# A change to a kernel

A Trainium2 kernel in raw Bass. Each change is traced through the code before it is run; then its result is given, and at the end why.

## The inputs

From the reference program:

~~~python
D_MODEL = 1024
BATCH = 1
SEQ = 512
DEPTH = 2
N_A = DEPTH // 2
N_B = DEPTH - N_A
N_HEADS = 16
HEAD_DIM = D_MODEL // N_HEADS
CONV_W = 31
FFN_DIM = 2816
FFN_CONV_W = 3
PLE_DIM = 256
Q_BLOCK = 128
LN_EPS = 1e-5
DN_ALPHA = (2.0 * DEPTH) ** 0.25
DN_BETA = (8.0 * DEPTH) ** -0.25
DEPTH_2 = 1
HEAD_DIM_2 = 64
ROPE_DIM = HEAD_DIM_2 // 4
ROPE_THETA = 500000.0
DIFF_HEADS = 4
DIFF_V_DIM = 2 * HEAD_DIM_2
NSA_HEADS = 8
NSA_KV_HEADS = 2
NSA_GROUP = NSA_HEADS // NSA_KV_HEADS
N_BRANCH = 3
CMP_BLOCK = 32
CMP_STRIDE = 16
CMP_HIDDEN = 4 * HEAD_DIM_2
SEL_BLOCK = 64
SEL_TOP_N = 16
WINDOW = 512
D_FF = 2816
SEL_Q_CHUNK = 64
MIX_WIDTH = DIFF_HEADS * DIFF_V_DIM + NSA_HEADS * HEAD_DIM_2
IN_SIZES = (DIFF_HEADS * 2 * HEAD_DIM_2, DIFF_HEADS * 2 * HEAD_DIM_2, DIFF_HEADS * DIFF_V_DIM,
            NSA_HEADS * HEAD_DIM_2) + (NSA_KV_HEADS * HEAD_DIM_2,) * 6 + (NSA_HEADS * N_BRANCH,)
IN_WIDTH = sum(IN_SIZES)
EPS = 1e-6
NEG_INF = -1e30
FORCE_SCORE = 1e9
def setup_inputs(seed=0):
    out = dict(first_inputs(seed))
    for name, value in second_inputs(seed + 1).items():
        if name != "x":
            out[name + "_2"] = value
    return out
def setup_inputs(seed=0):
    import zlib
    import numpy as np
    out = dict(_drawn_inputs(seed))
    spreads = {}
    factors = {'a_pw1_b': 4.302,
     'a_ln_g': 4.801,
     'a_ln_b': 4.452,
     'ffn_conv_b': 6.452,
     'lambda_k2_2': 40.875,
     'cmp_pe_k_2': 25.554,
     'a_pw2_b': 3.458}
    for name, (base, spread) in spreads.items():
        noise = np.random.default_rng([zlib.crc32(name.encode()), seed]).standard_normal(out[name].shape)
        drawn = base * np.exp(spread * noise) if base else spread * noise
        out[name] = jnp.asarray(drawn.astype(out[name].dtype))
    for name, factor in factors.items():
        out[name] = (out[name] * factor).astype(out[name].dtype)
    return out
~~~

## The kernel

This version passes the check below. Parts that the changes do not touch are left out, as marked.

~~~python
from contextlib import ExitStack
import concourse.bass as bass
from concourse import mybir
F32 = mybir.dt.float32
F32R = mybir.dt.float32r
BF16 = mybir.dt.bfloat16
ACT = mybir.ActivationFunctionType
ALU = mybir.AluOpType
AX_X = mybir.AxisListType.X
P = 128
S = 512
D = 1024
KT = D // P
# ... lines 14 to 18 left out
DVE_TAPS = CONV_W - PE_TAPS - POOL_TAPS
FINISH_AT = 10
FCONV_W = 3
QT = S // P
# ... lines 23 to 25 left out
ALPHA = 4.0 ** 0.25
# ... lines 27 to 44 left out
CHUNK = {}
NCHUNKS = 0
for _n, _k in COUNTS:
    CHUNK[_n] = NCHUNKS
# ... lines 49 to 61 left out
ROWS = ["pw2_b", "mix_g0", "mix_b0", "ffn_g0", "ffn_b0", "mix_g1", "mix_b1", "ffn_g1", "ffn_b1", "ff1_post", "mix_post",
# ... lines 63 to 83 left out
def item_bank(i):
    if i < 2:
        return 4 + i
    return (7, 6, 0)[i % 3] if i < 10 else (6, 7)[i % 2]
# ... lines 88 to 102 left out
def build_block(nc, ws, xT, xN, pT, params, consts, rope, w1, rows, out):
    with ExitStack() as ctx:
        def sb(name, shape, dt=F32):
            return ctx.enter_context(nc.sbuf_tensor(name, shape, dt))
        def sem(name):
            return ctx.enter_context(nc.semaphore(name))
        def overlay(specs):
            with ExitStack() as sub:
                return [sub.enter_context(nc.sbuf_tensor(n, s, d)) for n, s, d in specs]
# ... lines 112 to 114 left out
        xr = sb("xr", [P, QT, D])
        xH = sb("xH", [P, KT, S], F32R)
        xL = sb("xL", [P, KT, S], F32R)
        tmp = sb("tmp", [P, 10, S])
        b_row = sb("b_row", [P, D])
        par = sb("par", [P, NPAR])
        con = sb("con", [P, NCON])
        bcon = sb("bcon", [P, 3 * P], BF16)
        tri = sb("tri", [P, 2, P], F32R)
        rstd, vturn0 = b_row[:, 0:S], b_row[:, S:D]
        st = sb("st", [P, 288])
# ... lines 126 to 132 stand in the diff
        gpad, gH, gL, diagH, diagL, prods, pool_sum, dwH, dwL = overlay([
            ("gpad", [P, 2, GP], F32), ("gH", [P, 2, GP], F32R),
# ... lines 135 to 142 left out
        _, proj, pf, pH, pL = overlay([("pgap", [P, 14848], F32), ("proj", [P, QT, D], F32), ("pf", [P, 2, S], F32),
# ... lines 144 to 153 left out
        flat = tmp[:].rearrange("p a b -> p (a b)")
        prob = flat[:, 0:2 * SCORE_COLS].rearrange("p (m c) -> p m c", m=2)
        pre = flat[:, 2560:3584].rearrange("p (a b) -> p a b", a=2)
        rot = flat[:, 3584:4096]
# ... lines 158 to 165 stand in the diff
            return par[:, bass.ds(PCOL[name] + n, w)]
        def cc(name, w=P):
            return con[:, CCOL[name]:CCOL[name] + w]
        identB, maskSB, maskCB = bcon[:, 0:P], bcon[:, P:2 * P], bcon[:, 2 * P:3 * P]
# ... lines 170 to 176 left out
        x_high = sem("x_high")
        x_ready = sem("x_ready")
# ... lines 179 to 187 left out
        block_done = sem("block_done")
        block_taken = sem("block_taken")
        row_loaded = {n: sem(f"row_{n}") for n in ROWS}
        row_halved = sem("row_halved")
        neg_mean = sem("neg_mean")
        post_sum = sem("post_sum")
# ... lines 194 to 204 stand in the diff
        glu_pad = sem("glu_pad")
        glu_banks_free = sem("glu_banks_free")
# ... lines 207 to 222 left out
        ple_added = sem("ple_added")
# ... lines 224 to 300 left out
        FULL = {n: i for i, n in enumerate(["pw2", "down0", "wo", "down1", "down2", "wout", "down3"])}
        LN_OF = {n: i for i, n in enumerate(["pw2", "down0", "wo", "down1"])}
# ... lines 303 to 309 stand in the diff
        def figure(name, q, k):
            return stat[:, FULL[name] % 2, q, k:k + 1]
        block = ctx.enter_context(nc.Block())
        def fp(ap):
            return ap.bitcast(F32)
        @block.sync
        def _(sp_e):
# ... lines 317 to 375 left out
        def _(pe):
# ... lines 377 to 387 left out
            def first_pair(b0, b1, c):
                pe.wait_ge(low_ready, c + 2)
                for k in range(KT):
                    pe.wait_ge(x_ready, XV["in"] + k + 1)
                    cols = slice(k * P, k * P + P)
                    for i, b in enumerate((b0, b1)):
                        mm = three(b, ((c + i) % SLOTS, cols), xH[:, k, :], xL[:, k, :], k == 0, k == KT - 1)
                        if k == KT - 1:
                            mm.then_inc(chunk_done, 1)
            def by_tokens(bank, slot, half, rh, rl, start, stop):
                w = slice(half * S, half * S + S)
# ... lines 399 to 425 stand in the diff
                                       xL[:, k, HALF[h]], k == 0, k == KT - 1)
                            if h == 1 and k == KT - 1:
                                mm.then_inc(chunk_done, 1)
            def full_product(name, nk, rH, rL, ready, ready_base, banks_free):
                c0 = CHUNK[name]
                def one_k(k, first=False):
                    pe.wait_ge(low_ready, c0 + k + 1)
                    pe.wait_ge(ready, ready_base + k + 1)
# ... lines 434 to 470 left out
            def ffn(inst, xname):
# ... lines 472 to 475 left out
                if inst < 2:
                    pe.wait_ge(ple_sig, 8 * inst + 6)
                    tile_product(ps[4][:], c0, c0 % SLOTS)
# ... lines 479 to 487 stand in the diff
                        pe.wait_ge(h_made, t * 2 + (24 * inst + j + 1))
                        gate_and_up(j, t * 4 + (c0 + 2 * j))
                def banks_free(n):
                    if n == 0:
                        pe.wait_ge(h_made, 24 * inst + 24)
# ... lines 493 to 502 left out
            def ple(layer, xname):
                c0 = CHUNK[f"ple{layer}"]
                full = FULL[("pw2", "wo")[layer]]
                pe.wait_ge(p_ready, layer + 1)
                pe.wait_ge(low_ready, c0 + 2)
                for q in range(2):
# ... lines 509 to 522 stand in the diff
                    for q in qs:
                        t = slice(q * P, q * P + P)
                        for half in range(2):
                            mm = by_tokens(ps[2 * q + half], c % SLOTS, half, xH[:, k, t], xL[:, k, t], k == 0, last)
                            if last and (q, half) != (QT - 1, 1):
                                mm.then_inc(gate_done, 1)
                    return mm
                pe.wait_ge(proj_kept, QT * layer + QT)
# ... lines 531 to 537 stand in the diff
                for k in range(2, KT):
                    pe.wait_ge(x_ready, XV[xname] + KT + k + 1)
# ... lines 540 to 545 left out
            def conv_taps(n):
# ... lines 547 to 550 left out
                bank = ps[4 + j][:]
# ... lines 552 to 616 left out
            def pair(p, j, more, first=False):
# ... lines 618 to 633 left out
                if not more:
                    keep_warm(7, 10)
# ... lines 636 to 643 stand in the diff
                pair(p, p % 2, p < KT - 1, first=p == 0)
            pe.wait_ge(a_ready, 6 * KT)
# ... lines 646 to 784 left out
            def weigh_pair(i):
                j, branch = (i - DIFF_HEADS) // 2, (i - DIFF_HEADS) % 2
                v, bank = (vsN, vwN)[branch], ps[sum_bank(j)]
# ... lines 788 to 799 left out
                for g in range(2):
                    r = slice(DH * g, DH * g + DH)
                    pe.matmul(bank[r, 0:P], v[:, 0, r], turned_block(g, 0, 0), start=False, stop=False,
                              skip_group_check=True)
            def weigh_compressed(j):
                pe.wait_ge(pct_ready, j // 2 + 1)
                r = slice(DH * (j % 2), DH * (j % 2) + DH)
# ... lines 807 to 813 stand in the diff
                pe.matmul(ps[3 + i], cc("swap"), kcvc[:, i, :], start=True, stop=True).then_inc(swapped, 1)
# ... lines 815 to 870 left out
        def _(act):
# ... lines 872 to 876 left out
            def high_after(c, t=0):
                act.wait_ge(chunk_done, t * SLOTS + (c + 1))
                high(c + LEAD, t)
# ... lines 880 to 921 left out
            def load_row(name, to):
                act.dma_start(to, rows[ROWS.index(name)]).then_inc(row_loaded[name], 16)
            steps = [0]
            def inverse_std(name, q, total, to, eps):
                act.activation(figure(name, q, 9), figure(name, q, total), ACT.Ln, scale=1.0 / D,
                               bias=cc("eps", 2)[:, eps:eps + 1]).then_inc(stat_step, 1)
                steps[0] += 1
                act.wait_ge(stat_step, steps[0])
                ins = act.activation(figure(name, q, to), figure(name, q, 9), ACT.Exp, scale=-0.5)
# ... lines 931 to 949 stand in the diff
                else:
                    act.wait_ge(chunk_done, CHUNK[name] + dict(COUNTS)[name])
                act.activation(squares[:], banks[:, 2 * q:2 * q + 2, :].rearrange("p a b -> p (a b)"), ACT.Square,
                               accum_out=figure(name, q, 3)).then_inc(post_sum, 1)
                act.wait_ge(post_sum, QT * FULL[name] + q + 1)
                inverse_std(name, q, 3, 4, 1)
                act.sem_inc(post_std, 1)
# ... lines 957 to 988 stand in the diff
                def keep(q):
                    if q < QT - 1:
                        act.wait_ge(proj_done, (QT - 1) * layer + q + 1)
                    else:
# ... lines 993 to 1016 stand in the diff
                        act.wait_ge(gate_done, 7 * layer + b + 1)
                    else:
                        act.wait_ge(chunk_done, c0 + KT + 2)
                    act.activation(gates[:, b // 2, (b % 2) * S:(b % 2) * S + S], ps[b], ACT.Sigmoid).then_inc(ple_sig, 1)
                high_after(c0 + KT + 1)
            def p_parts(layer):
                act.wait_ge(p_loaded, 16 * layer + 16)
                for k in range(2):
                    act.activation(pH[:, k, :], pf[:, k, :], ACT.Copy).then_inc(p_high, 1)
            def ffn(inst):
# ... lines 1027 to 1030 left out
                with act.Fori(0, FT // 2) as t:
                    for j in range(2):
                        f = t * 2 + j
                        high_after(c0 + 2 * j, t)
                        if inst < 2:
                            act.wait_ge(h_made, t * 2 + (24 * inst + j + 1))
                            act.activation(tmp[:, j, :], ps[4 + 2 * j][:], ACT.Identity,
                                           scale=pc(f"fcw{inst}", f * FCONV_W + 2), bias=pc(f"fcb{inst}", f))\
# ... lines 1039 to 1052 left out
            for n in range(KT):
# ... lines 1054 to 1069 left out
                for i in range(POOL_TAPS):
                    tap = PE_TAPS + i
                    act.activation(prods[:, i, :], gpad[:, j, tap:tap + S], ACT.Copy, scale=pc("dw_w", n * CONV_W + tap))\
                        .then_inc(prod_ready, 1)
            act.preload_act_table_set("natural_log_exp_and_others")
# ... lines 1075 to 1089 stand in the diff
                    act.activation(qT[:, j, :], ps[7][:], ACT.Copy, scale=DH ** -0.5).then_inc(qkv_copied, 1)
                elif which == 1:
                    act.activation(kT[:, j, :], ps[6][:], ACT.Copy).then_inc(qkv_copied, 1)
                else:
                    act.activation(vT[:], ps[7 if p else 5][:], ACT.Copy).then_inc(qkv_copied, 1)
# ... lines 1095 to 1142 left out
            act.sem_inc(q_free, 1)
# ... lines 1144 to 1146 left out
            for p in range(KT):
                pair(p, p % 2, p < KT - 1, first=p == 0)
# ... lines 1149 to 1173 stand in the diff
                act.activation(g_row, g_row, ACT.Copy, scale=0.5).then_inc(row_halved, 1)
            def post_and_pre(name, xname, following):
                high(CHUNK[following] + 1)
# ... lines 1177 to 1190 stand in the diff
            act.wait_ge(chunk_done, CHUNK["down2"] + FT)
            act.dma_start(ropeT[:].rearrange("p a t -> p (a t)"), rope).then_inc(rope_loaded, 16)
            for kv in range(2):
                act.dma_start(w1b[:, kv, :], w1[kv]).then_inc(w1_loaded, 16)
            c0 = CHUNK["hybrid"]
            def copy_turned_item(i):
# ... lines 1197 to 1202 left out
                else:
                    dst = {"vs": vsN[:], "vw": vwN[:], "dv": dvN[:, h % 2, :, :]}[name]
                    ins = act.activation(dst, ps[b].rearrange("p (q g) -> p q g", q=QT), ACT.Copy)
# ... lines 1206 to 1310 left out
        def _(dve):
# ... lines 1312 to 1322 left out
            def conf_norm():
# ... lines 1324 to 1327 left out
                for n in range(KT + 2):
                    if n < KT:
                        dve.tensor_tensor(tmp[:, n, :], tmp[:, n, :], rstd, ALU.mult).then_inc(normed, 1)
                    if n >= 2:
                        dve.wait_ge(affine, 2 * (n - 2) + 2)
                        dve.tensor_tensor(cL[:, n - 2, :], tmp[:, n - 2, :], fp(cH[:, n - 2, :]), ALU.subtract)\
                            .then_inc(c_ready, 1)
            def wait_block(name, q):
                if q < QT - 1:
# ... lines 1337 to 1397 stand in the diff
                    i = dve.tensor_tensor(pL[:, k, :], pf[:, k, :], fp(pH[:, k, :]), ALU.subtract)
# ... lines 1399 to 1410 stand in the diff
                dve.sem_inc(h_made, 2)
                with dve.Fori(0, FT // 2) as t:
                    for j in range(2):
                        f = t * 2 + j
                        if inst < 2:
                            dve.wait_ge(tap2, t * 2 + (FT * inst + j + 1))
# ... lines 1417 to 1433 left out
            steps = DVE_TAPS + 2
# ... lines 1435 to 1440 left out
            for n in range(KT):
# ... lines 1442 to 1449 left out
                for i in range(DVE_TAPS):
# ... lines 1451 to 1456 left out
                    if i == 0:
                        ins = dve.tensor_scalar(sums[0], g, w, pc("dw_b", n), ALU.mult, ALU.add)
                    elif i == 1:
                        ins = dve.tensor_scalar(sums[1], g, w, None, ALU.mult)
                    else:
                        dst = tmp[:, n, :] if i == DVE_TAPS - 1 else sums[i % 2]
                        ins = dve.scalar_tensor_tensor(dst, g, w, sums[i % 2], ALU.mult, ALU.add)
# ... lines 1464 to 1468 left out
                dve.wait_ge(taps, steps * n + DVE_TAPS + 1)
                dve.wait_ge(pool_added, (POOL_TAPS - 1) * (n + 1))
                dve.tensor_tensor(tmp[:, n, :], tmp[:, n, :], pool_sum[:, j, :], ALU.add).then_inc(taps, 1)
            finish_conv(KT - 1)
            conf_norm()
            ple_parts(0)
            dve.wait_ge(xN_loaded, 16)
# ... lines 1476 to 1495 stand in the diff
                    dve.scalar_tensor_tensor(lg[:, h, off:off + w], ps[3 * h + b][:, 0:w], 0.0, lg[:, h, off:off + w],
                                             ALU.max, ALU.add).then_inc(sp_ready, 1)
            def softplus_low(p, h):
                dve.wait_ge(sp_high, p * 2 + (h + 1))
                dve.tensor_tensor(spL[:, h, :], lg[:, h, :], fp(spH[:, h, :]), ALU.subtract).then_inc(sp_low, 1)
            def pair(p):
# ... lines 1502 to 1507 left out
                dve.tensor_tensor(mL[:, m, :].rearrange("p o t -> p (o t)"), ps[6][:],
                                  fp(mH[:, m, :].rearrange("p o t -> p (o t)")), ALU.subtract).then_inc(m_ready, 1)
# ... lines 1510 to 1546 stand in the diff
            dve.wait_ge(lam_steps, 1)
            dve.tensor_reduce(st[:, 128:130], st[:, 0:2 * DH].rearrange("p (a d) -> p a d", a=2), AX_X, ALU.add)\
                .then_inc(lam_steps, 1)
            hybrid0 = CHUNK["hybrid"]
# ... lines 1551 to 1564 left out
            def finish_copy(i):
                dve.wait_ge(swapped, i + 1)
                blk = (blk_k, blk_v)[i]
                for odd in range(2):
                    r = slice(DH * odd, DH * odd + DH)
                    for g in range(2):
                        src = kcvc[r, i, :] if g == odd else ps[3 + i][r, :]
                        src = src.rearrange("p (c s two) -> p s c two", s=8, two=2)
# ... lines 1573 to 1706 left out
            for i in range(DIFF_HEADS, MAPS + 1):
# ... lines 1708 to 1721 left out
                if ends:
                    n = 2 * j - 2
                    dve.wait_ge(x_high, XV["mixer"] + n + 1)
                    dve.scalar_tensor_tensor(xL[:, n, :], ps[sum_bank(j)], pc("subln"), fp(xH[:, n, :]), ALU.mult,
                                             ALU.subtract).then_inc(x_ready, 1)
                    dve.wait_ge(x_high, XV["mixer"] + n + 2)
# ... lines 1728 to 1741 stand in the diff
    def by_output(w):
        n = w.shape[1] // P
        return w.reshape(KT, P, n, P).transpose(2, 1, 0, 3).reshape(n, P, KT * P)
    def by_k(w):
        return w.reshape(w.shape[0] // P, P, D)
# ... lines 1747 to 1750 left out
    at = np.concatenate([[0], np.cumsum(sizes)])
# ... lines 1752 to 1796 left out
    row = {"pw2_b": a["a_pw2_b"][0], "ff1_post": a["ff1_norm_post_2"][0], "mix_post": a["mix_norm_post_2"][0],
           "ff2_post": a["ff2_norm_post_2"][0]}
# ... lines 1799 to 1847 left out
~~~

## The check

Each version is built for the chip and then run in the instruction-level simulator with its race detector on. The run must end, and the outputs must be finite and agree with the reference within bounds. A version can fail by a data race, a semaphore race, a deadlock, NaN or inf, wrong values, a read of memory that it has not written, or a refusal by the build. The simulator fills memory that was never written with NaN and refuses most reads of bytes that still belong to an earlier tile.

## Change 1, to the kernel above

~~~diff
--- before.py
+++ after.py
@@ -126,7 +126,7 @@
         stat = sb("stat", [P, 2, QT, 10])
         sq = [tmp[:, 8, :], tmp[:, 9, :]]
         g_row = tmp[:, 8:10, :].rearrange("p a b -> p (a b)")
-        squares, = overlay([("squares", [P, D], F32)])
+        squares, turner = overlay([("squares", [P, D], F32), ("turner", [P, QT, P], F32)])
         hH, hL = overlay([("hH", [P, FT, S], F32R), ("hL", [P, FT, S], F32R)])
         GP = CONV_W - 1 + S
         cH, cL = overlay([("cH", [P, KT, S], F32R), ("cL", [P, KT, S], F32R)])
@@ -158,8 +158,7 @@
         blk_k = flat[:, 4096:4096 + NC * CMP_BLOCK].rearrange("p (s g c) -> p s g c", s=PAIRS, g=2)
         junk = flat[:, 4096:4096 + S]
         gates = flat[:, 0:QT * D].rearrange("p (q d) -> p q d", q=QT)
-        ring = tmp[:, 0:2, :].rearrange("p a (b t) -> p (a b) t", b=2)
-        scaled_x = flat[:, 1024:4096].rearrange("p (a d) -> p a d", a=3)
+        xg = flat[:, 0:QT * D].rearrange("p (q d) -> p q d", q=QT)
         banks = ctx.enter_context(nc.psum_tensor("banks", [P, 8, 512], F32))
         ps = [banks[:, i, :] for i in range(8)]
         def pc(name, n=0, w=1):
@@ -194,11 +193,10 @@
         pre_sum = sem("pre_sum")
         stat_step = sem("stat_step")
         post_std = sem("post_std")
-        x_unit = sem("x_unit")
-        x_affine = sem("x_affine")
+        x_centred = sem("x_centred")
+        gained = sem("gained")
         x_normed = sem("x_normed")
         x_turned = sem("x_turned")
-        tile_scaled = sem("tile_scaled")
         res_step = sem("res_step")
         xN_loaded = sem("xN_loaded")
         glu_sig = sem("glu_sig")
@@ -303,7 +301,11 @@
         POST_OF = {n: i for i, n in enumerate(["down2", "wout", "down3"])}
         PRE_OF = {n: i for i, n in enumerate(["down1", "down2", "wout"])}
         TURN = {n: i for i, n in enumerate(["mix0", "ffn0", "mix1", "ff1_pre", "mix_pre", "ff2_pre"])}
-        RES_STEPS = [QT, 3 * QT, 5 * QT, 7 * QT]
+        RES_STEPS = [2 * QT, 3 * QT, 4 * QT, 5 * QT]
+        TURN_BANKS = {"mix0": ((4, 5, 6, 7), (4, 5, 6, 7)), "ffn0": ((0, 1, 2, 3), (4, 5, 0, 1))}
+        TURN_BANKS["mix1"] = TURN_BANKS["mix0"]
+        for n in ("ff1_pre", "mix_pre", "ff2_pre"):
+            TURN_BANKS[n] = ((0, 1, 2, 3), (6, 7, 0, 1))
         XV = {"in": 0, "mix0": KT, "ffn0": 3 * KT, "mix1": 5 * KT, "ff1_pre": 7 * KT, "mix_pre": 9 * KT,
               "mixer": 11 * KT, "ff2_pre": 12 * KT}
         HALF = [slice(0, S // 2), slice(S // 2, S)]
@@ -399,27 +401,36 @@
                 pe.matmul(bank, rh, wH[:, slot, w], start=start, stop=False)
                 pe.matmul(bank, rl, wH[:, slot, w], start=False, stop=False)
                 return pe.matmul(bank, rh, wL[:, slot, w], start=False, stop=stop)
-            def turn_half(xname, h, b0, src):
-                i = TURN[xname]
-                pe.wait_ge(x_normed, QT * i + 2 * h + 2)
-                for b in range(4):
-                    for n in (2 * b, 2 * b + 1):
-                        for q in (2 * h, 2 * h + 1):
-                            o = (n % 2) * 2 * P + (q % 2) * P
-                            mm = pe.transpose(ps[b0 + b][:, o:o + P], src(q)[:, n * P:n * P + P], cc("ident"))
-                    mm.then_inc(x_turned, 1)
-            def in_place(q):
+            def turn_block(xname, q, src):
+                h = q // 2
+                pe.wait_ge(x_normed, QT * TURN[xname] + q + 1)
+                for n in range(KT):
+                    bank = ps[TURN_BANKS[xname][h][n // 2]]
+                    o = (n % 2) * 2 * P + (q % 2) * P
+                    mm = pe.matmul(bank[:, o:o + P], src(q)[:, n * P:n * P + P], turner[:, q, :], start=True, stop=True)
+                    if q % 2 and n % 2:
+                        mm.then_inc(x_turned, 1)
+            def centred(name):
+                def src(q):
+                    pe.wait_ge(x_centred, QT * LN_OF[name] + q + 1)
+                    return xg[:, q, :]
+                return src
+            def updated(q):
                 return xr[:, q, :]
-            def in_ring(q):
-                return scaled_x[:, q % 3, :]
-            def first_chunks(outs, c, xname, src, turn_at=KT):
-                turn_half(xname, 0, 0, src)
+            def first_chunks(outs, c, name, xname, src, turn_at, fill):
+                pe.wait_ge(block_taken, 8 * FULL[name] + 4)
+                turn_block(xname, 0, src)
+                turn_block(xname, 1, src)
                 pe.wait_ge(low_ready, c + 2)
+                pe.wait_ge(block_taken, 8 * FULL[name] + (8 if xname == "ffn0" else 6))
+                for _ in range(fill):
+                    pe.matmul(outs[0][:, 0:3 * P], identB, bcon[:], start=True, stop=True)
                 for h in range(2):
                     for k in range(KT):
-                        if KT * h + k == turn_at:
-                            pe.wait_ge(tile_scaled, 2 * KT * TURN[xname] + KT)
-                            turn_half(xname, 1, 0, src)
+                        for q in (2, 3):
+                            if KT * h + k == turn_at[q - 2]:
+                                pe.wait_ge(block_taken, 8 * FULL[name] + 8)
+                                turn_block(xname, q, src)
                         pe.wait_ge(x_ready, XV[xname] + KT * h + k + 1)
                         for i, b in enumerate(outs):
                             mm = three(b[:, HALF[h]], ((c + i) % SLOTS, slice(k * P, k * P + P)), xH[:, k, HALF[h]],
@@ -479,9 +490,10 @@
                     tile_product(ps[5][:], c0 + 1, (c0 + 1) % SLOTS)
                     pe.wait_ge(ple_sig, 8 * inst + 8)
                 else:
-                    pe.wait_ge(block_taken, 8 * FULL["down1" if inst == 2 else "wout"] + 6)
-                    first_chunks((ps[4], ps[5]), c0, xname, in_ring)
-                    pe.wait_ge(block_taken, 8 * FULL["down1" if inst == 2 else "wout"] + 8)
+                    if inst == 2:
+                        first_chunks((ps[4], ps[5]), c0, "down1", xname, updated, (6, 8), 8)
+                    else:
+                        first_chunks((ps[4], ps[5]), c0, "wout", xname, updated, (4, 8), 8)
                 gate_and_up(1, c0 + 2)
                 with pe.Fori(1, FT // 2) as t:
                     for j in range(2):
@@ -509,14 +521,17 @@
                     pe.wait_ge(block_taken, 8 * full + 2 * q + 2)
                     project_p(layer, q).then_inc(proj_done, 1)
                 pe.wait_ge(block_taken, 8 * full + 8)
-                turn_half(xname, 0, 4, in_place)
+                src = centred(("pw2", "wo")[layer])
+                turn_block(xname, 0, src)
+                turn_block(xname, 1, src)
                 for q in range(2, QT):
                     pe.wait_ge(proj_kept, QT * layer + q - 1)
                     mm = project_p(layer, q)
                     if q < QT - 1:
                         mm.then_inc(proj_done, 1)
-                pe.wait_ge(tile_scaled, 2 * KT * TURN[xname] + KT)
-                turn_half(xname, 1, 4, in_place)
+                pe.wait_ge(x_ready, XV[xname] + KT)
+                turn_block(xname, 2, src)
+                turn_block(xname, 3, src)
                 def gate(k, qs, last=False):
                     c = c0 + 2 + k
                     pe.wait_ge(low_ready, c + 1)
@@ -531,7 +546,7 @@
                 for k in range(2):
                     pe.wait_ge(x_ready, XV[xname] + k + 1)
                     gate(k, (0, 1))
-                pe.wait_ge(tile_scaled, 2 * KT * TURN[xname] + 2 * KT)
+                pe.wait_ge(x_ready, XV[xname] + 2 * KT)
                 for k in range(2):
                     pe.wait_ge(x_ready, XV[xname] + KT + k + 1)
                     gate(k, (2, 3)).then_inc(chunk_done, 1)
@@ -636,8 +651,7 @@
                 values(p, j)
                 if more:
                     turn_values(p + 1, 1 - j)
-            pe.wait_ge(block_taken, 8 * FULL["down0"] + 8)
-            first_chunks((ps[7], ps[6]), c0, "ffn0", in_place, KT // 2)
+            first_chunks((ps[7], ps[6]), c0, "down0", "ffn0", centred("down0"), (4, 6), 3)
             project(0, 0, 2)
             turn_values(0, 0)
             for p in range(KT):
@@ -807,7 +821,7 @@
                 pe.matmul(ps[sum_bank(j)], vcBD[r, :], pcT[r, j // 2, :], start=False, stop=True,
                           skip_group_check=True).then_inc(o_ready, 1)
             pe.wait_ge(block_taken, 8 * FULL["down2"] + 6)
-            first_chunks((ps[item_bank(0)], ps[item_bank(1)]), c0, "mix_pre", in_ring)
+            first_chunks((ps[item_bank(0)], ps[item_bank(1)]), c0, "down2", "mix_pre", updated, (4, 8), 8)
             project_item(2)
             for i in range(2):
                 pe.wait_ge(item_read[4 + i], 1)
@@ -931,19 +945,18 @@
                 ins.then_inc(stat_step, 1)
                 steps[0] += 1
                 act.wait_ge(stat_step, steps[0])
-            def unit_block(name, q, ready):
-                i = QT * LN_OF[name] + q + 1
-                act.wait_ge(neg_mean, i)
+            def turning_matrix(name, q, std):
+                act.activation(turner[:, q, :], cc("ident"), ACT.Copy, scale=figure(name, q, std)).then_inc(x_normed, 1)
+            def deviation(name, q):
+                act.wait_ge(neg_mean, QT * LN_OF[name] + q + 1)
                 act.activation(squares[:], xr[:, q, :], ACT.Square, bias=figure(name, q, 2),
                                accum_out=figure(name, q, 3)).then_inc(post_sum, 1)
                 act.wait_ge(post_sum, QT * FULL[name] + q + 1)
                 inverse_std(name, q, 3, 4, 0)
-                act.activation(figure(name, q, 5), figure(name, q, 4), ACT.Copy, scale=figure(name, q, 2))\
-                    .then_inc(stat_step, 1)
-                steps[0] += 1
-                act.wait_ge(stat_step, steps[0])
-                act.activation(xr[:, q, :], xr[:, q, :], ACT.Identity, scale=figure(name, q, 4),
-                               bias=figure(name, q, 5)).then_inc(ready, 1)
+                act.sem_inc(post_std, 1)
+            def unit_block(name, q):
+                deviation(name, q)
+                turning_matrix(name, q, 4)
             def post_block(name, q):
                 if q < QT - 1:
                     act.wait_ge(block_done, (QT - 1) * FULL[name] + q + 1)
@@ -957,32 +970,33 @@
             def pre_block(name, xname, q):
                 i = PRE_OF[name]
                 if name == "down1":
-                    act.wait_ge(x_affine, q + 1)
+                    act.wait_ge(res_step, RES_STEPS[2] + q + 1)
                 else:
                     act.wait_ge(block_taken, 8 * FULL[name] + 2 * q + 2)
-                if q == QT - 1:
-                    act.wait_ge(x_turned, 8 * TURN[xname] + 4)
-                act.activation(scaled_x[:, q % 3, :], xr[:, q, :], ACT.Square, accum_out=figure(name, q, 6))\
-                    .then_inc(pre_sum, 1)
+                act.activation(squares[:], xr[:, q, :], ACT.Square, accum_out=figure(name, q, 6)).then_inc(pre_sum, 1)
                 act.wait_ge(pre_sum, QT * i + q + 1)
                 inverse_std(name, q, 6, 7, 1)
-                act.activation(scaled_x[:, q % 3, :], xr[:, q, :], ACT.Copy, scale=figure(name, q, 7))\
-                    .then_inc(x_normed, 1)
-            def high_half(xname, h, at=None):
-                for n in range(KT):
-                    if n == 5 and at:
-                        at()
-                    i = KT * h + n
-                    act.wait_ge(tile_scaled, 2 * KT * TURN[xname] + i + 1)
-                    act.activation(xH[:, n, HALF[h]], ring[:, i % 4, :], ACT.Copy).then_inc(x_high, 1)
-            def layer_norm(name, xname, following):
+                turning_matrix(name, q, 7)
+            def high_tiles(xname, h, lo, hi, shift=None, gain=None):
+                for b in range(lo, hi):
+                    act.wait_ge(x_turned, 8 * TURN[xname] + 4 * h + b + 1)
+                    bank = ps[TURN_BANKS[xname][h][b]]
+                    for n in (2 * b, 2 * b + 1):
+                        if shift:
+                            ins = act.activation(xH[:, n, HALF[h]], bank[:, HALF[n % 2]], ACT.Identity, bias=pc(shift, n))
+                        else:
+                            ins = act.activation(xH[:, n, HALF[h]], bank[:, HALF[n % 2]], ACT.Copy, scale=pc(gain, n))
+                        ins.then_inc(x_high, 1)
+            def layer_norm(name, xname, shift, following):
                 c = CHUNK[following]
                 high(c + 1)
-                for q in range(QT):
-                    unit_block(name, q, x_normed)
+                for q in range(3):
+                    unit_block(name, q)
+                high_tiles(xname, 0, 0, 3, shift=shift)
+                unit_block(name, 3)
+                high_tiles(xname, 0, 3, 4, shift=shift)
                 high_after(c - 1)
-                high_half(xname, 0)
-                high_half(xname, 1)
+                high_tiles(xname, 1, 0, 4, shift=shift)
             def mix_norm(layer):
                 name, xname = ("pw2", "wo")[layer], f"mix{layer}"
                 c0 = CHUNK[f"ple{layer}"]
@@ -993,24 +1007,27 @@
                         act.wait_ge(chunk_done, c0 + 2)
                     act.activation(proj[:, q, :], banks[:, 2 * (q % 2):2 * (q % 2) + 2, :].rearrange("p a b -> p (a b)"),
                                    ACT.Copy).then_inc(proj_kept, 1)
+                if layer == 0:
+                    act.wait_ge(res_step, QT)
+                load_row(f"mix_b{layer}", b_row[:])
                 high(c0 + 1)
                 for q in range(QT):
-                    unit_block(name, q, x_normed)
+                    unit_block(name, q)
                 high_after(c0 - 1)
                 keep(0)
+                high_tiles(xname, 0, 0, 2, shift=f"mix_b{layer}")
+                keep(1)
                 high(c0 + LEAD)
-                keep(1)
-                high_half(xname, 0, lambda: keep(2))
+                high_tiles(xname, 0, 2, 4, shift=f"mix_b{layer}")
+                keep(2)
                 keep(3)
-                high_half(xname, 1)
+                high_tiles(xname, 1, 0, 4, shift=f"mix_b{layer}")
             def ple(layer):
                 c0 = CHUNK[f"ple{layer}"]
-                act.wait_ge(res_step, RES_STEPS[2 * layer])
-                load_row(f"mix_g{layer}", g_row)
-                load_row(f"mix_b{layer}", b_row[:])
                 for i in range(1, KT + 1):
                     high_after(c0 + i)
                 act.preload_act_table(ACT.Sigmoid)
+                act.wait_ge(res_step, RES_STEPS[2 * layer])
                 act.wait_ge(x_ready, XV[f"mix{layer}"] + 2 * KT)
                 for b in range(8):
                     if b < 7:
@@ -1075,15 +1092,16 @@
             conf_norm()
             act.wait_ge(normed, KT)
             load_row("pw2_b", b_row[:])
+            load_row("mix_g0", g_row)
             p_parts(0)
             highs("pw2")
             mix_norm(0)
             ple(0)
-            act.wait_ge(res_step, RES_STEPS[1])
+            act.wait_ge(res_step, RES_STEPS[0])
             load_row("ffn_g0", g_row)
             load_row("ffn_b0", b_row[:])
             ffn(0)
-            layer_norm("down0", "ffn0", "qkv")
+            layer_norm("down0", "ffn0", "ffn_b0", "qkv")
             def copy_qkv(p, j, which):
                 act.wait_ge(chunk_done, CHUNK["qkv"] + 3 * p + which + 1)
                 if which == 0:
@@ -1149,25 +1167,29 @@
             act.wait_ge(m_ready, KT)
             load_p(1)
             p_parts(1)
+            act.wait_ge(res_step, RES_STEPS[1])
+            load_row("mix_g1", g_row)
             highs("wo")
             mix_norm(1)
             ple(1)
-            act.wait_ge(res_step, RES_STEPS[3])
+            act.wait_ge(res_step, RES_STEPS[2])
             load_row("ffn_g1", g_row)
             load_row("ffn_b1", b_row[:])
             ffn(1)
             high(CHUNK["gateup2"] + 1)
-            unit_block("down1", 0, x_unit)
-            unit_block("down1", 1, x_unit)
+            deviation("down1", 0)
+            deviation("down1", 1)
             pre_block("down1", "ff1_pre", 0)
             pre_block("down1", "ff1_pre", 1)
-            unit_block("down1", 2, x_unit)
-            high_after(CHUNK["gateup2"] - 1)
-            unit_block("down1", 3, x_unit)
-            high_half("ff1_pre", 0)
+            deviation("down1", 2)
+            high_tiles("ff1_pre", 0, 0, 2, gain="ff1_pre")
+            deviation("down1", 3)
+            high_tiles("ff1_pre", 0, 2, 4, gain="ff1_pre")
             pre_block("down1", "ff1_pre", 2)
             pre_block("down1", "ff1_pre", 3)
-            high_half("ff1_pre", 1)
+            high_after(CHUNK["gateup2"] - 1)
+            high_tiles("ff1_pre", 1, 0, 4, gain="ff1_pre")
+            act.wait_ge(res_step, RES_STEPS[3])
             load_row("ff1_post", g_row)
             def halve_row(name):
                 act.wait_ge(row_loaded[name], 16)
@@ -1177,14 +1199,15 @@
                 post_block(name, 0)
                 post_block(name, 1)
                 pre_block(name, xname, 0)
+                post_block(name, 2)
                 pre_block(name, xname, 1)
-                post_block(name, 2)
                 post_block(name, 3)
+                high_tiles(xname, 0, 0, 2, gain=xname)
+                pre_block(name, xname, 2)
+                high_tiles(xname, 0, 2, 4, gain=xname)
+                pre_block(name, xname, 3)
                 high_after(CHUNK[following] - 1)
-                high_half(xname, 0)
-                pre_block(name, xname, 2)
-                pre_block(name, xname, 3)
-                high_half(xname, 1)
+                high_tiles(xname, 1, 0, 4, gain=xname)
             halve_row("ff1_post")
             ffn(2)
             post_and_pre("down2", "mix_pre", "hybrid")
@@ -1337,61 +1360,43 @@
                     dve.wait_ge(block_done, (QT - 1) * FULL[name] + q + 1)
                 else:
                     dve.wait_ge(chunk_done, CHUNK[name] + dict(COUNTS)[name])
-            def add_block(name, q):
+            def add_block(name, q, factor=1.0):
                 wait_block(name, q)
                 for half in range(2):
                     w = slice(half * S, half * S + S)
-                    dve.scalar_tensor_tensor(xr[:, q, w], ps[2 * q + half], 1.0, xr[:, q, w], ALU.mult, ALU.add,
+                    dve.scalar_tensor_tensor(xr[:, q, w], xr[:, q, w], factor, ps[2 * q + half], ALU.mult, ALU.add,
                                              accum_out=figure(name, q, half)).then_inc(block_taken, 1)
                 dve.wait_ge(block_taken, 8 * FULL[name] + 2 * q + 2)
                 dve.tensor_scalar(figure(name, q, 2), figure(name, q, 0), figure(name, q, 1), -1.0 / D, ALU.add, ALU.mult)\
                     .then_inc(neg_mean, 1)
-            def update_block(name, row, q):
-                dve.wait_ge(post_std, QT * POST_OF[name] + q + 1)
+            def centre_block(name, q):
+                dve.wait_ge(neg_mean, QT * LN_OF[name] + q + 1)
+                dve.scalar_tensor_tensor(xg[:, q, :], xr[:, q, :], figure(name, q, 2), g_row, ALU.add, ALU.mult)\
+                    .then_inc(x_centred, 1)
+            def finish_block(name, q):
+                dve.wait_ge(post_std, QT * FULL[name] + q + 1)
+                dve.wait_ge(x_centred, QT * LN_OF[name] + q + 1)
+                dve.scalar_tensor_tensor(xr[:, q, :], xg[:, q, :], figure(name, q, 4), b_row[:], ALU.mult, ALU.add)\
+                    .then_inc(res_step, 1)
+            def update_block(name, q):
+                dve.wait_ge(post_sum, QT * FULL[name] + q + 1)
                 for half in range(2):
                     w = slice(half * S, half * S + S)
-                    dve.scalar_tensor_tensor(ps[2 * q + half], ps[2 * q + half], figure(name, q, 4), g_row[:, w], ALU.mult,
-                                             ALU.mult).then_inc(x_affine, 1)
+                    dve.tensor_tensor(ps[2 * q + half], ps[2 * q + half], g_row[:, w], ALU.mult).then_inc(gained, 1)
+                dve.wait_ge(post_std, QT * FULL[name] + q + 1)
                 for half in range(2):
                     w = slice(half * S, half * S + S)
-                    dve.wait_ge(x_affine, QT + 8 * POST_OF[name] + 2 * q + half + 1)
-                    dve.tensor_tensor(xr[:, q, w], ps[2 * q + half], xr[:, q, w], ALU.add).then_inc(block_taken, 1)
-            def scale_half(name, xname, h, b0, g, b=None):
-                i0 = KT * h
-                t0 = 2 * KT * TURN[xname]
-                for n in range(KT + 2):
-                    if n < KT:
-                        i = i0 + n
-                        dve.wait_ge(x_turned, 8 * TURN[xname] + 4 * h + n // 2 + 1)
-                        if i >= 4:
-                            dve.wait_ge(x_ready, XV[xname] + i - 3)
-                        src = ps[b0 + n // 2][:, HALF[n % 2]]
-                        if b:
-                            ins = dve.tensor_scalar(ring[:, i % 4, :], src, pc(g, n), pc(b, n), ALU.mult, ALU.add)
-                        else:
-                            ins = dve.tensor_scalar(ring[:, i % 4, :], src, pc(g, n), None, ALU.mult)
-                        ins.then_inc(tile_scaled, 1)
-                    if n >= 2:
-                        m = n - 2
-                        i = i0 + m
-                        if i == 6:
-                            dve.wait_ge(post_sum, QT * FULL[name] + QT)
-                        dve.wait_ge(x_high, XV[xname] + i + 1)
-                        dve.tensor_tensor(xL[:, m, HALF[h]], ring[:, i % 4, :], fp(xH[:, m, HALF[h]]), ALU.subtract)\
+                    dve.wait_ge(gained, 8 * POST_OF[name] + 2 * q + half + 1)
+                    dve.scalar_tensor_tensor(xr[:, q, w], ps[2 * q + half], figure(name, q, 4), xr[:, q, w], ALU.mult,
+                                             ALU.add).then_inc(block_taken, 1)
+            def low_tiles(xname, h, lo, hi, shift=None, gain=None):
+                for b in range(lo, hi):
+                    dve.wait_ge(x_high, XV[xname] + KT * h + 2 * b + 2)
+                    bank = ps[TURN_BANKS[xname][h][b]]
+                    for n in (2 * b, 2 * b + 1):
+                        dve.scalar_tensor_tensor(xL[:, n, HALF[h]], bank[:, HALF[n % 2]], pc(shift or gain, n),
+                                                 fp(xH[:, n, HALF[h]]), ALU.add if shift else ALU.mult, ALU.subtract)\
                             .then_inc(x_ready, 1)
-            res = [0]
-            def residual(g, b):
-                dve.wait_ge(row_loaded[g], 16)
-                dve.wait_ge(row_loaded[b], 16)
-                for q in range(QT):
-                    dve.scalar_tensor_tensor(xr[:, q, :], xr[:, q, :], ALPHA, g_row, ALU.mult, ALU.mult).then_inc(res_step, 1)
-                res[0] += QT
-                for q in range(QT):
-                    dve.wait_ge(res_step, res[0] - QT + q + 1)
-                    dve.scalar_tensor_tensor(xr[:, q, :], b_row[:], ALPHA, xr[:, q, :], ALU.mult, ALU.add)\
-                        .then_inc(res_step, 1)
-                res[0] += QT
-                dve.wait_ge(res_step, res[0])
             def ple_parts(layer):
                 for k in range(2):
                     dve.wait_ge(p_high, 2 * layer + k + 1)
@@ -1399,12 +1404,14 @@
                     if k == 1:
                         i.then_inc(p_ready, 1)
             def ple(layer):
+                dve.wait_ge(res_step, RES_STEPS[2 * layer])
                 for q in range(QT):
                     dve.wait_ge(ple_sig, 8 * layer + 2 * q + 2)
                     dve.wait_ge(proj_kept, QT * layer + q + 1)
                     dve.tensor_tensor(gates[:, q, :], gates[:, q, :], proj[:, q, :], ALU.mult).then_inc(ple_step, 1)
                     dve.wait_ge(ple_step, QT * layer + q + 1)
-                    dve.tensor_tensor(xr[:, q, :], xr[:, q, :], gates[:, q, :], ALU.add).then_inc(ple_added, 1)
+                    dve.scalar_tensor_tensor(xr[:, q, :], xr[:, q, :], ALPHA, gates[:, q, :], ALU.mult, ALU.add)\
+                        .then_inc(ple_added, 1)
                 dve.wait_ge(ple_added, QT * layer + QT)
             def ffn(inst):
                 c0 = CHUNK[f"gateup{inst}"]
@@ -1476,20 +1483,30 @@
             dve.wait_ge(row_loaded["pw2_b"], 16)
             for q in range(QT):
                 dve.scalar_tensor_tensor(xr[:, q, :], xr[:, q, :], ALPHA, b_row[:], ALU.mult, ALU.add).then_inc(res_step, 1)
-            res[0] += QT
-            dve.wait_ge(res_step, res[0])
+            dve.wait_ge(res_step, QT)
+            dve.wait_ge(row_loaded["mix_g0"], 16)
             for q in range(QT):
                 add_block("pw2", q)
-            scale_half("pw2", "mix0", 0, 4, "mix_g0", "mix_b0")
-            scale_half("pw2", "mix0", 1, 4, "mix_g0", "mix_b0")
-            residual("mix_g0", "mix_b0")
+                centre_block("pw2", q)
+            for h in range(2):
+                low_tiles("mix0", h, 0, 4, shift="mix_b0")
+            dve.wait_ge(row_loaded["mix_b0"], 16)
+            for q in range(QT):
+                finish_block("pw2", q)
             ple(0)
             ffn(0)
+            dve.wait_ge(row_loaded["ffn_g0"], 16)
+            dve.wait_ge(row_loaded["ffn_b0"], 16)
             for q in range(QT):
                 add_block("down0", q)
-            scale_half("down0", "ffn0", 0, 0, "ffn_g0", "ffn_b0")
-            scale_half("down0", "ffn0", 1, 0, "ffn_g0", "ffn_b0")
-            residual("ffn_g0", "ffn_b0")
+                if q < 3:
+                    centre_block("down0", q)
+            low_tiles("ffn0", 0, 0, 2, shift="ffn_b0")
+            centre_block("down0", 3)
+            low_tiles("ffn0", 0, 2, 4, shift="ffn_b0")
+            low_tiles("ffn0", 1, 0, 4, shift="ffn_b0")
+            for q in range(QT):
+                finish_block("down0", q)
             def softplus(p, h):
                 dve.wait_ge(ln_ready, p * 2 + (h + 1))
                 for b, off, w in BANKS3:
@@ -1510,37 +1527,44 @@
             with dve.Fori(0, KT) as p:
                 pair(p)
             ple_parts(1)
+            dve.wait_ge(res_step, RES_STEPS[1])
+            dve.wait_ge(row_loaded["mix_g1"], 16)
             for q in range(QT):
-                add_block("wo", q)
-            scale_half("wo", "mix1", 0, 4, "mix_g1", "mix_b1")
-            scale_half("wo", "mix1", 1, 4, "mix_g1", "mix_b1")
-            residual("mix_g1", "mix_b1")
+                add_block("wo", q, ALPHA)
+                centre_block("wo", q)
+            for h in range(2):
+                low_tiles("mix1", h, 0, 4, shift="mix_b1")
+            dve.wait_ge(row_loaded["mix_b1"], 16)
+            for q in range(QT):
+                finish_block("wo", q)
             ple(1)
             ffn(1)
-            def affine_block(q):
-                dve.wait_ge(x_unit, q + 1)
-                dve.tensor_tensor(xr[:, q, :], xr[:, q, :], g_row, ALU.mult).then_inc(res_step, 1)
-                res[0] += 1
-                dve.wait_ge(res_step, res[0])
-                dve.tensor_tensor(xr[:, q, :], xr[:, q, :], b_row[:], ALU.add).then_inc(x_affine, 1)
             dve.wait_ge(row_loaded["ffn_g1"], 16)
             dve.wait_ge(row_loaded["ffn_b1"], 16)
             add_block("down1", 0)
+            centre_block("down1", 0)
             add_block("down1", 1)
-            affine_block(0)
-            affine_block(1)
+            finish_block("down1", 0)
+            centre_block("down1", 1)
+            finish_block("down1", 1)
             add_block("down1", 2)
+            centre_block("down1", 2)
             add_block("down1", 3)
-            affine_block(2)
-            scale_half("down1", "ff1_pre", 0, 0, "ff1_pre")
-            affine_block(3)
-            scale_half("down1", "ff1_pre", 1, 0, "ff1_pre")
+            low_tiles("ff1_pre", 0, 0, 2, gain="ff1_pre")
+            finish_block("down1", 2)
+            centre_block("down1", 3)
+            low_tiles("ff1_pre", 0, 2, 4, gain="ff1_pre")
+            finish_block("down1", 3)
+            low_tiles("ff1_pre", 1, 0, 4, gain="ff1_pre")
+            dve.wait_ge(res_step, RES_STEPS[3])
             ffn(2)
             dve.wait_ge(row_halved, 1)
-            for q in range(QT):
-                update_block("down2", "ff1_post", q)
-            scale_half("down2", "mix_pre", 0, 0, "mix_pre")
-            scale_half("down2", "mix_pre", 1, 0, "mix_pre")
+            for q in range(3):
+                update_block("down2", q)
+            low_tiles("mix_pre", 0, 0, 2, gain="mix_pre")
+            update_block("down2", 3)
+            low_tiles("mix_pre", 0, 2, 4, gain="mix_pre")
+            low_tiles("mix_pre", 1, 0, 4, gain="mix_pre")
             lam = pc("lams", 0, 4 * DH).rearrange("p (a b d) -> p a b d", a=2, b=2)
             dve.tensor_tensor(st[:, 0:2 * DH].rearrange("p (a d) -> p a d", a=2), lam[:, :, 0, :], lam[:, :, 1, :],
                               ALU.mult).then_inc(lam_steps, 1)
@@ -1728,14 +1752,16 @@
                     dve.tensor_tensor(xL[:, n + 1, :], ps[sum_bank(j - 1)], fp(xH[:, n + 1, :]), ALU.subtract)\
                         .then_inc(x_ready, 1)
             dve.wait_ge(row_loaded["mix_post"], 16)
-            for q in range(QT):
-                update_block("wout", "mix_post", q)
-            scale_half("wout", "ff2_pre", 0, 0, "ff2_pre")
-            scale_half("wout", "ff2_pre", 1, 0, "ff2_pre")
+            for q in range(3):
+                update_block("wout", q)
+            low_tiles("ff2_pre", 0, 0, 2, gain="ff2_pre")
+            update_block("wout", 3)
+            low_tiles("ff2_pre", 0, 2, 4, gain="ff2_pre")
+            low_tiles("ff2_pre", 1, 0, 4, gain="ff2_pre")
             ffn(3)
             dve.wait_ge(row_halved, 2)
             for q in range(QT):
-                update_block("down3", "ff2_post", q)
+                update_block("down3", q)
 def lay_out(inputs):
     import numpy as np
     a = {k: np.asarray(v) for k, v in inputs.items()}
~~~

### Trace

1. Hunks in order.
 - `turner` [P,4,128] F32 joins the `squares` overlay.
 - `xg` = `flat[0:4096]` replaces `ring` and `scaled_x`.
 - Semaphores `x_centred` and `gained` replace `x_unit`, `x_affine` and `tile_scaled`.
 - `RES_STEPS` becomes [8,12,16,20], and `TURN_BANKS` is added.
 - PE: `turn_block` (matmul by a scaled identity), `first_chunks` with fills and split turns, the `ple` turns.
 - ACT: `turning_matrix`, `deviation`, `high_tiles`, moved row loads, new orders in `mix_norm`, `layer_norm` and `post_and_pre`.
 - DVE: `add_block` factor, `centre_block`, `finish_block`, `update_block`, `low_tiles`, ALPHA moved into `ple` and `add_block("wo")`.

2. Space and aliasing. `squares` takes bytes 0–4095 of the overlay and `turner` 4096–6143, over `hH` tile 2 (2048 bytes a tile) and `cH` tile 2. `hH`+`hL` is 90112 bytes if FT is 22, so the region does not grow. ACT writes `turner` after `neg_mean` for block q, hence after `block_done`. Could the product still read tile 2 for later blocks? The body of `full_product` is left out. `squares` already lands on tiles 0 and 1 at that moment; whether tile 2 is finished too is not printed, so no fault is shown there.

3. Is the turn correct? `pe.matmul(bank, src(q)[:, nP:..], turner[:, q, :])` gives src.T @ diag(std), so column t is scaled by token t's figure. Each 128-column group has `start=True, stop=True`. The Trainium skill's PSUM page says a start clears bits over the bank and leaves data, so the four groups of one bank keep their values. The operands are F32 in SBUF and the output is 512 bytes in one bank.

4. Reading `turner` and its scale: `inverse_std` ends with a wait on `stat_step`, then `turning_matrix` increments `x_normed`. PE waits `QT*TURN+q+1`. One increment per q over six names gives 4 per name, matching. `x_turned` rises at odd q and odd n: 4 per half, 8 per name, matching `8*TURN + 4*h + b + 1`.

5. Bank reuse for h=1. For mix_pre the banks are (6,7,0,1) and `turn_at` is (4,8). At k=4 PE has already passed `x_ready` XV+4, so DVE has finished tiles 0–3, that is banks 0 and 1; DVE itself waited for `x_high` of both tiles in the bank. Banks 6 and 7 follow `block_taken` 8. ffn0 uses (4,5,0,1) at (4,6), outputs in 7 and 6: disjoint. ff1_pre turns at (6,8): later still. In `ple`, q=2 reuses banks 4–7 after `x_ready` XV+KT, and gates for q=2,3 come after XV+2*KT.

6. Fills: `outs[0][:, 0:3*P]` with `identB` is written after `block_taken` 6 (8 for ffn0), so ps[4] or ps[7] is free. The group stops at once and the real chunk starts with `k == 0`.

7. Removed wait: `block_taken ... + 8` after `first_chunks`. `gate_and_up(1, …)` appears to use banks 6 and 7, which held turned tiles. The inner loops passed `block_taken` 8 and `x_ready` for all 16 tiles, which closes it.

8. `res_step`: pw2_b gives 4, finish pw2 8, down0 12, wo 16, down1 20. `ple` waits 8 and 16; `pre_block("down1")` waits 16+q+1; the mix_g1 load waits 12; ffn_g1/b1 wait 16; ff1_post waits 20. All agree.

9. Row buffers. mix_g0 goes into tmp rows 8 and 9 after `normed` KT, when `rstd` and hence the squared sums are finished. mix_b0 replaces pw2_b after `res_step` 4, the last read of pw2_b. mix_b1 has no wait of its own, yet ACT has waited for 12. Each `finish_block` and `centre_block` run is preceded by its `row_loaded` wait.

10. `xg` lifetime. In mix, ACT overwrites it as `gates` after `res_step` 8 and `x_ready` 2*KT, so both DVE and PE readers are done. For ffn0, `finish_block("down0")` reads it after the low tiles while ACT may start `pair(0)`. Would ACT write `flat` early? The pair's buffers are left out; the printed `softplus` follows the finishes on DVE. No printed line conflicts.

11. `xr` in place: `finish_block` waits `post_std`, raised after the ACT Square has been waited for. `post_std` now counts over `FULL`: deviations for indices 0–3, `post_block` for 4–6, four each, so the numbers agree. The PE source for LN-only turns is `xg`, untouched by the rewrite of `xr`; for ff1_pre it is the finished `xr`.

12. `update_block` multiplies PSUM in place. Could ACT still be squaring that bank? It first waits `post_sum` `QT*FULL+q+1`. Then `gained` 8*POST_OF+2q+half+1 orders the second read. Every `scalar_tensor_tensor` has at most one PSUM input, as the skill requires.

13. Deadlock, mix_pre. ACT: post 0, 1, pre 0, post 2, pre 1, post 3, high 0–1, pre 2, high 2–3, pre 3. DVE: update 0, 1, 2, low 0–1, update 3, low 2–3. Update 2 needs post 2, which needs only pre 0. High 0–1 needs turns of q 0 and 1, needing `block_taken` 4 in `first_chunks` and 6 just before it. Update 3 needs post 3 and low 0–1; pre 3 needs update 3. PE at k=4 needs `block_taken` 8 and pre 2. No cycle.

14. Deadlock, down1: finish 0 needs deviation 0; pre 0 and 1 need finish 0 and 1; high 0–1 then frees low 0–1, then finish 2, and pre 2 waits for it after high 2–3. That chain advances. In mix, keep(0), high 0–1, keep(1), high 2–3 release projections 2 and 3 through `proj_kept`, and h=1 follows `x_ready` KT. In ffn0, centre 3 follows low 0–1, and PE wants q=3 only at k=6. All advance.

15. Values: LN output stays unscaled; ALPHA is applied in `ple` for ffn0 and down1 and in `add_block("wo", q, ALPHA)`. `low_tiles` recomputes bank+shift or bank*gain minus the high part, the same formula as `high_tiles`. The residual sum is unchanged.

16. The riskiest new accesses are `turner` over tile 2 and `xg` read late in ffn0; within the printed lines the first is ordered through `x_normed` and `x_turned`, the second through DVE order before `softplus`. No printed line produces a fault, so a pass is forecast, with residual doubt on a race in left-out lines.

Verdict before the run: it passes the check (chance of passing: 77 in 100).

### Result

The version passed the check. It also gave the right result on a Trainium2 chip.

## Why change 1 passed

A near version failed with a data race:

~~~text
PsumBankConflict: PSUM bank conflict (core 0): PE WRITE(banks) and the earlier DVE READ(banks) both use PSUM bank 2, partitions 0-31, and nothing orders them: the earlier instruction is DVE instruction #346 and engine PE is only synchronized with DVE instructions through #345.
[cut]
~~~

From that version to this one:

~~~diff
--- before.py
+++ after.py
@@ -419,4 +419,5 @@
                 return xr[:, q, :]
             def first_chunks(outs, c, name, xname, src, turn_at, fill):
+                pe.wait_ge(block_taken, 8 * FULL[name] + 4)
                 turn_block(xname, 0, src)
                 turn_block(xname, 1, src)
~~~

The weak point is the first turn after the "down0" and "wout" products. `turn_block(xname, 0, src)` loops over all `KT` tiles, and `TURN_BANKS` puts the first half in banks 0, 1, 2 and 3. Block 0's product fills only banks 0 and 1; banks 2 and 3 hold block 1, which DVE reads in `add_block` or `update_block`. The turn's own waits, `x_normed` and for "down0" `x_centred`, cover DVE's reads of block 0 alone.

`pe.wait_ge(block_taken, 8 * FULL[name] + 4)` closes this: each block raises `block_taken` by 2, so +4 means that blocks 0 and 1 are both taken.

The near version lacks just that line. Its message has PE writing bank 2 against DVE instruction #346, with PE synchronized only through #345. Likely #345 is `centre_block("down0", 0)` and #346 the `ps[2 * q + half]` read of `add_block("down0", 1)`, which follows it on DVE; the message does not name the pair. The rule, no unordered access by two engines to one bank and quadrant, stands in the message and on the Trainium skill's PSUM page. For "down1" the `res_step` wait in `pre_block` already follows `add_block("down1", 1)` on DVE, and `ple` waits for `block_taken` +8.

The trace in hindsight. The forecast was right, but the access that most needed a guard was not examined. Step 5 treats bank reuse mainly for "h=1" and for `ple`; the first turn over banks 2 and 3 is never tested. Step 13 touches the line, "needing `block_taken` 4", only as a deadlock edge. Step 16 names `turner` and `xg` as the riskiest instead.

Step 13 is false in "which needs only pre 0": `post_block` 2 also waits for `block_done`, and posts 0 and 1 precede it on ACT. The conclusion of no cycle stands.

Steps 2 and 10 lean on left-out lines, about tile 2 and the pair's buffers; the pass settles those doubts for this check, and the chip run gave the right result. Step 2's "after `neg_mean`" holds only for the layer norms: for "down2" and "wout" the matrix is written after `pre_block`'s wait on `block_taken`. Step 16 claims more than the printed lines show: `x_normed` and `x_turned` order `turner` against the turns, not against a product's reads of `hH` tile 2, and DVE order alone does not hold back ACT's writes to `flat`.

To carry over. When a PE turn of one block is released per block but writes every bank of a half, check that the wait covers the DVE reads of each other block whose product lies in those banks, not only the block being turned.
